# A change to a kernel

A Trainium2 kernel in raw Bass. Each change is traced through the code before it is run; then its result is given, and at the end why.

## The inputs

From the reference program:

~~~python
D_MODEL = 1024
BATCH = 1
SEQ = 1024
DEPTH = 1
D_MIX = D_MODEL
POOL_WIDTH = D_MIX // 4
POOL_WINDOWS = (2, 4, 8, 16)
N_POOL_GROUPS = len(POOL_WINDOWS)
POOL_GROUP_DIM = POOL_WIDTH // N_POOL_GROUPS
SSD_WIDTH = D_MIX - POOL_WIDTH
SSD_HEAD_DIM = 64
SSD_HEADS = SSD_WIDTH // SSD_HEAD_DIM
SSD_GROUPS = 4
SSD_HEADS_PER_GROUP = SSD_HEADS // SSD_GROUPS
SSD_STATE = 128
SSD_CONV = 4
SSD_CHUNK = 128
SSD_CONV_DIM = SSD_WIDTH + 2 * SSD_GROUPS * SSD_STATE
IN_PROJ_DIM = POOL_WIDTH + SSD_WIDTH + SSD_CONV_DIM + SSD_HEADS
N_EXPERT_GROUPS = 4
EXPERTS_PER_GROUP = 8
N_EXPERTS = N_EXPERT_GROUPS * EXPERTS_PER_GROUP
TOP_K = 2
EXPERT_FF = 512
MOE_BLOCK = 128
NORM_EPS = 1e-6
N_MIXERS = 4
HEAD_DIM = 64
N_Q_HEADS = D_MODEL // HEAD_DIM
N_KV_HEADS = 4
GQA_GROUP = N_Q_HEADS // N_KV_HEADS
ATTN_Q_DIM = N_Q_HEADS * HEAD_DIM
ATTN_KV_DIM = N_KV_HEADS * HEAD_DIM
ATTN_IN_DIM = ATTN_Q_DIM + 2 * ATTN_KV_DIM
SWA_WINDOW = 128
SWA_BLOCK = 128
MOBA_BLOCK = 256
def setup_inputs(seed=0):
    out = dict(first_inputs(seed))
    for name, value in second_inputs(seed + 1).items():
        if name != "x":
            out[name + "_2"] = value
    return out
def setup_inputs(seed=0):
    import zlib
    import numpy as np
    out = dict(_drawn_inputs(seed))
    spreads = {}
    factors = {'b_group': 6.06,
     'b_router': 4.984,
     'norm_mix_2': 5.799,
     'norm_ffn_2': 4.076,
     'swa_sinks_2': 31.464}
    for name, (base, spread) in spreads.items():
        noise = np.random.default_rng([zlib.crc32(name.encode()), seed]).standard_normal(out[name].shape)
        drawn = base * np.exp(spread * noise) if base else spread * noise
        out[name] = __import__('jax').numpy.asarray(drawn.astype(out[name].dtype))
    for name, factor in factors.items():
        out[name] = (out[name] * factor).astype(out[name].dtype)
    return out
~~~

## The kernel

This version passes the check below. Parts that the changes do not touch are left out, as marked.

~~~python
from contextlib import ExitStack, contextmanager
import concourse.bass as bass
from concourse import mybir
import numpy as np
ALU = mybir.AluOpType
ACT = mybir.ActivationFunctionType
AX = mybir.AxisListType
F32 = mybir.dt.float32
F32R = mybir.dt.float32r
I32 = mybir.dt.int32
P = 128
T = 1024
D = 1024
KT = D // P
# ... lines 15 to 17 left out
EARLY = 2
CONV = 4
HEADS, HD, GROUPS, STATE = 12, 64, 4, 128
HPG = HEADS // GROUPS
CH = 128
NCH = T // CH
EG, EPG = 4, 8
NE = EG * EPG
FF = 512
TOK = 32
CT = P // TOK
EARLY = 3
NGRP = -(-(2 * T // TOK + NE - 1) // CT)
NTAB = NGRP * CT + CT
# ... lines 32 to 37 stand in the diff
Q_HEADS, KV_HEADS = 16, 4
FFT = 2816 // P
FF_DOWN, FF_LAST = 4, 6
ORDER = (4, 5, 6, 7, 0, 1, 2, 3)
EPS = 1e-6
BIG = 3.0e38
ROUND = 1.5 * 2.0 ** 23
MOD_FIRST = 6
CREDIT = 400
FIRST = ((0, 0), (0, 1), (0, 2), (0, 3), (0, 4), (1, 0), (1, 1), (1, 2), (1, 3), (1, 4)) + tuple((h, k) for k in range(5, KT) for h in range(2))
LAG = 4
COLS = {}
_at = 0
for _n, _w in (("b_ada", 48), ("conv_w", CONV_T * CONV), ("conv_b", CONV_T), ("d_skip", SSD_T),
# ... lines 52 to 54 left out
    COLS[_n] = slice(_at, _at + _w)
    _at += _w
NCOLS = _at
CONSTS = {}
_at = 0
for _n, _w in (("ident", P), ("ones", P), ("upto", P), ("pool_first", 32), ("pool_inv", 2), ("before", P),
               ("iota8", 8), ("iota128", P), ("group_steps", NGRP), ("tokid", NT),
               ("prio", NE), ("rank_at", NE)):
    CONSTS[_n] = slice(_at, _at + _w)
    _at += _w
NCONST, NEARLY = _at, CONSTS["before"].start
class Lane:
# ... lines 67 to 70 left out
    def start(self, eng):
        self.e = eng
        eng.sem_inc(self.sem, CREDIT)
# ... lines 74 to 76 left out
    def __call__(self, ins, name=None):
# ... lines 78 to 98 left out
class Stage:
    def __init__(self, nc, name, counts, marks):
        self.nc, self.name, self.counts, self.marks = nc, name, counts, marks
        self.ctx, self.sems, self.open = ExitStack(), [], False
# ... lines 103 to 108 left out
    def __exit__(self, *a):
        self.ctx.close()
    def sb(self, name, shape, dt=F32):
        return self.ctx.enter_context(self.nc.sbuf_tensor(f"{self.name}_{name}", shape, dt))
    def ps(self, name, shape, dt=F32):
        return self.ctx.enter_context(self.nc.psum_tensor(f"{self.name}_{name}", shape, dt))
    def sem(self, name):
        self.sems.append(self.ctx.enter_context(self.nc.semaphore(f"{self.name}_{name}")))
# ... lines 117 to 124 left out
class Steps:
# ... lines 126 to 128 left out
    def start(self, e, eng):
        for n in self.owner[eng]:
            e.sem_inc(self.sem[n], self.lead)
    def done(self, ins, name):
        ins.then_inc(self.sem[name], 1)
    def skip(self, e, name):
        e.sem_inc(self.sem[name], 1)
    def wait(self, e, name, step):
        e.wait_ge(self.sem[name], step + (self.lead + 1))
class Gemm:
    def __init__(self, st, kt=KT, psum=True, given=None, name="w"):
# ... lines 140 to 148 left out
        self.s_loaded = [st.sem(f"{name}_loaded{b}") for b in range(2)]
# ... lines 150 to 153 left out
    def load(self, sp, i, base, b, src, kt=KT):
        sp.wait_ge(self.s_split, 2 * i + (base + b + 1))
        sp.dma_start(self.raw[:, b, 0:kt * P], src).then_inc(self.s_loaded[b], 16)
    def split(self, pool, i, base, b, kt=KT):
        raw, hi, lo = (x[:, b, 0:kt * P] for x in (self.raw, self.hi, self.lo))
        pool.wait_ge(self.s_loaded[b], 16 * i + 16 * (base // 2 + 1))
        pool.wait_ge(self.s_mult, 2 * i + (base + b + 1))
        pool.nop(nofuse=True)
# ... lines 162 to 164 left out
    def first(self, sp=None, by=None, srcs=()):
        for b in range(2):
            if sp:
                sp.dma_start(self.raw[:, b, :], srcs[b]).then_inc(self.s_loaded[b], 16)
            if by:
                if b == 0:
                    by.sem_inc(self.s_split, 2)
                by.wait_ge(self.s_loaded[b], 16)
                by.nop(nofuse=True)
                by.tensor_copy(self.hi[:, b, :], self.raw[:, b, :]).then_inc(self.s_first, 1)
                by.wait_ge(self.s_first, b + 1)
                by.tensor_tensor(self.lo[:, b, :], self.raw[:, b, :], self.hi[:, b, :].bitcast(F32), ALU.subtract).then_inc(self.s_split, 1)
    def after_first(self, pool):
        pool.wait_ge(self.s_split, 4)
        pool.sem_inc(self.s_hi, 2)
    def mult(self, pe, i, base, b, xh, xl, kt=KT, hs=(0, HALF), before=None, to=None):
        pe.wait_ge(self.s_split, 2 * i + (base + b + 3))
        pe.wait_ge(self.s_emptied, 2 * i + (base + b + 1))
        for h in hs:
            o = self.acc[b][:, h:h + HALF] if to is None else self.acc[b][:, to:to + HALF]
            for k in range(kt):
                if before and h == hs[0]:
                    before(k)
                for t, (w, x) in enumerate(((self.hi, xh), (self.hi, xl), (self.lo, xh))):
# ... lines 189 to 197 left out
class PerPair:
    def __init__(self, st, name, per=1):
        self.sem, self.per = st.sem("p_" + name), per
    def start(self, e):
        e.sem_inc(self.sem, 2 * self.per)
# ... lines 203 to 215 left out
class Kernel:
    def __init__(self, nc, ins, out, counts, marks):
        self.nc, self.ins, self.out, self.counts, self.marks = nc, ins, out, counts, marks
# ... lines 219 to 227 left out
    def build(self, upto=None):
        nc = self.nc
        with ExitStack() as ctx:
            sb = lambda n, s, d=F32: ctx.enter_context(nc.sbuf_tensor(n, s, d))
# ... lines 232 to 236 left out
            self.x = sb("x_res", [P, KT, T])
            x_at = nc.sbuf_base - 4 * KT * T
            self.s_xout = ctx.enter_context(nc.semaphore("x_out"))
            self.xt_dram = nc.dram_tensor("xt_scratch", (P, KT, T), F32).ap()
            self.acs_dram = nc.dram_tensor("acs_scratch", (NCH, HEADS, CH), F32).ap()
            self.h_dram = nc.dram_tensor("h_scratch", (T, D), F32).ap()
            self.xs_dram = nc.dram_tensor("xs_scratch", (KT // 2, P, T), F32).ap()
            self.blk_dram = nc.dram_tensor("blk_scratch", (8, 7, P, HALF), F32).ap()
            self.a_dram = nc.dram_tensor("a_scratch", (FF_LAST, P, T), F32).ap()
            self.y_dram = nc.dram_tensor("y_scratch", (NGRP * P, D), F32).ap()
            with nc.sbuf_tensor("xh_mix", [P, KT, T], F32R) as self.xh, nc.sbuf_tensor("xl_mix", [P, KT, T], F32R) as self.xl:
# ... lines 248 to 257 stand in the diff
            with self.weights:
                self.weights.sb("room", [P, FF // P // 2 + RING, 2 * D])
                self.wup = self.places[:, 0:KT // 2, :].rearrange("p a (b d) -> p (a b) d", b=2)
                self.wdown = self.places[:, KT // 2:NPAIR, :].rearrange("p a (b d) -> p (a b) d", b=2)
                self.xg, self.idx = self.weights.sb("xg", [P, D]), self.weights.sb("idx", [P, 1], I32)
                self.s_idx, self.s_g = self.weights.sem("idx"), self.weights.sem("gathered")
                self.gate2 = self.weights.sb("gate2", [P, YW])
# ... lines 265 to 271 stand in the diff
    def col(self, name, k=0, n=1):
        a = COLS[name].start + k
        return self.cols[:, a:a + n]
    def const(self, name, rows=P):
        at = CONSTS[name]
        if at.start >= NEARLY:
            return self.late[0:rows, at.start - NEARLY:at.stop - NEARLY]
        return self.consts[0:rows, at]
    def rstd(self, st, sq_sum, total, rstd, name="rstd", after=None):
        def pe(e):
            after(e)
# ... lines 283 to 285 left out
        def dve(e):
            st.wait(e, st.pe, name + "_sum")
            st.dve(e.tensor_scalar(rstd[:, :], total[:, :], 1.0 / D, EPS, ALU.mult, ALU.add))
# ... lines 289 to 294 left out
    def scale_split(self, st, rstd, scale, shift, tmp, rstd_name):
        lanes = {0: st.dve, 1: st.dve if shift is not None else st.pool}
        def lo(e, k):
            st.wait(e, st.act, f"hi{k}")
            hi, out, t = self.xh[:, k, :].bitcast(F32), self.xl[:, k, :], tmp[:, k % 4, :]
            if shift is None:
                ins = e.tensor_tensor(out, t, hi, ALU.subtract)
            else:
                ins = e.scalar_tensor_tensor(out, t, shift[:, k:k + 1], hi, ALU.add, ALU.subtract)
# ... lines 304 to 345 left out
    def modulation(self, st, wa, silu_c, s_wa, first, trips, per=3):
        s_ada = st.sem("ada")
        def load(e, i):
            for k in range(per):
                e.wait_ge(s_ada, per * i + (k + 1))
                e.dma_start(wa[k], self.ins["w_ada"][per * i + (first + k)]).then_inc(s_wa[k], 16)
        def dve(e, i):
            for k in range(per):
                e.wait_ge(s_wa[k], 16 * i + 16)
                e.scalar_tensor_tensor(wa[k], wa[k], 1.0, silu_c[:, :], ALU.mult, ALU.mult,
                                       accum_out=self.mod[:, bass.ds(per * i + (first + k), 1)]).then_inc(s_ada, 1)
        def finish(e):
            e.wait_ge(s_ada, per + per * trips)
            ts = slice(first, 48)
            b = self.cols[:, COLS["b_ada"].start + first:COLS["b_ada"].start + 48]
            st.dve(e.tensor_tensor(self.mod[:, ts], self.mod[:, ts], b, ALU.add))
            st.dve.settle()
            one = slice(8, 16) if first == 0 else slice(32, 40)
            st.dve(e.tensor_scalar(self.mod[:, one], self.mod[:, one], 1.0, None, ALU.add), "mod")
        return load, dve, finish, s_ada
    def mixer_in(self):
        ins, nc = self.ins, self.nc
# ... lines 368 to 371 left out
        self.xbc = self.keep.enter_context(nc.sbuf_tensor("xbc", [P, CONV_T, T], F32))
        self.dt_tok, self.acs_tok = (self.keep.enter_context(nc.sbuf_tensor(n, [P, NCH * HEADS], F32)) for n in ("dt_tok", "acs_tok"))
        x = self.x
        order = [t for k in range(KT) for t in (KT + k, k)] + [2 * KT, 2 * KT + 1, 46, 47]
        with self.stage("in") as st:
            g = Gemm(st)
            raw = st.sb("raw", [P, 2, PAD + T])
# ... lines 379 to 382 left out
            wa_own = st.sb("wa", [P, D])
# ... lines 384 to 387 left out
            silu_c, rbc, junk = wrk[:, 1, 0:D], wrk[:, 0, 0:T], self.acc_sq
# ... lines 389 to 394 left out
            halves = [slice(h * HALF, (h + 1) * HALF) for h in range(2)]
# ... lines 396 to 400 left out
            W = ins["w_in"]
# ... lines 402 to 406 left out
            with st.block() as blk:
                @blk.sync
                def _(e):
# ... lines 410 to 415 left out
                    def weights(b):
                        e.dma_start(g.raw[:, b, :], W[b]).then_inc(g.s_loaded[b], 16)
# ... lines 418 to 434 left out
                    for b in range(2):
                        g.load(e, 0, 2, b, W[2 + b])
                    st.wait(e, st.act, f"raw{NT - 1}")
                    e.dma_start(self.xt_dram, x[:, :, :]).then_inc(self.s_xout, 16)
                    e.wait_ge(self.s_xout, 16)
                    st.wait(e, st.dve, "scaled%d%d" % FIRST[-1])
                    with e.Fori(0, N_SILU) as i:
                        g.load(e, i, 4, 0, W[2 * i + 4])
                        ada_load(e, i)
                        g.load(e, i, 4, 1, W[2 * i + 5])
                    e.dma_start(wpool[:, :, :], ins["w_pool"]).then_inc(s_wp, 16)
                    for n in range(4 + 2 * N_SILU, LAST - 1):
                        g.load(e, 0, *side(n), W[n])
# ... lines 448 to 450 left out
                    g.load(e, 0, *side(LAST - 1), W[LAST - 1])
                    e.wait_ge(s_acs, 16)
                @blk.gpsimd
                def _(e):
                    st.pool.start(e)
                    g.first(by=e)
# ... lines 457 to 463 left out
                def _(e):
                    st.pe.start(e)
                    e.sem_inc(g.s_mult, 2)
# ... lines 467 to 478 left out
                    def product(b, h, k):
                        for t, (w, v) in enumerate(((g.hi, self.xh), (g.hi, self.xl), (g.lo, self.xh))):
# ... lines 481 to 503 left out
                    with e.Fori(0, N_SILU - 1) as i:
                        for b in range(2):
                            g.mult(e, i, 2, b, self.xh, self.xl)
                    for n in range(CONV_T, U + 1):
                        g.mult(e, 0, *side(n), self.xh, self.xl)
# ... lines 509 to 515 left out
                    g.mult(e, 0, *side(U + 1), self.xh, self.xl)
# ... lines 517 to 524 left out
                    for j in range(POOL_T):
                        g.mult(e, 0, *side(V + j), self.xh, self.xl)
# ... lines 527 to 535 left out
                    for n in range(V + POOL_T, LAST):
                        g.mult(e, 0, *side(n), self.xh, self.xl)
                @blk.scalar
                def _(e):
# ... lines 540 to 552 left out
                    def roots(q):
                        st.wait(e, st.dve, f"inv{q}")
                        c = slice(NB * q, NB * q + NB)
# ... lines 556 to 639 left out
                def _(e):
                    st.dve.start(e)
                    e.sem_inc(g.s_emptied, 2)
                    e.sem_inc(s_ada, 4)
                    st.dve(e.memset(raw[:, :, 0:PAD], 0.0), "zeros")
                    e.wait_ge(s_cols, 32)
                    ones = slice(KT, 2 * KT)
# ... lines 647 to 654 left out
                    def inverse(q):
                        c = slice(NB * q, NB * q + NB)
                        st.wait(e, st.act, f"sq{NB * q + NB - 1}")
                        st.dve(e.tensor_scalar(root[:, c], sums[:, c], 1.0 / D, EPS, ALU.mult, ALU.add))
# ... lines 659 to 664 left out
                    def biased(k):
                        e.wait_ge(s_first_ada, 2 * k + 2)
                        c = slice(k, KT + k + 1, KT)
# ... lines 668 to 674 left out
                    def low(n):
                        h, k = FIRST[n]
                        st.wait(e, st.act, f"hi{h}{k}")
                        st.dve(e.scalar_tensor_tensor(self.xl[:, k, halves[h]], tmp[n % 4], self.mod[:, k:k + 1],
# ... lines 679 to 761 left out
                    for j in range(POOL_T):
# ... lines 763 to 775 left out
                        for half, src in ((0, s), (1, r)):
                            rows = slice(64 * half, 64 * half + 64)
                            first = self.consts[rows, CONSTS["pool_first"].start + 16 * j:CONSTS["pool_first"].start + 16 * j + 16]
# ... lines 779 to 789 left out
    def ssd(self):
        ins, xbc, zs = self.ins, self.xbc, self.zs
        keep = lambda n, shape: self.keep.enter_context(self.nc.sbuf_tensor(n, shape, F32))
        self.member, self.member_t, self.w_first = keep("member", [P, SSD_T, 32]), keep("member_t", [P, SSD_T, P]), keep("w_first", [P, 2, D])
        self.s_member, self.s_w_first = (self.keep.enter_context(self.nc.semaphore(n)) for n in ("member_loaded", "w_first_loaded"))
        with self.stage("ssd") as st:
# ... lines 796 to 824 left out
            with st.block() as blk:
# ... lines 826 to 856 left out
                def _(e):
# ... lines 858 to 873 left out
                    def outputs(c):
# ... lines 875 to 879 left out
                        for w, x, last in ((xdt, m[b], False), (state, ce[c % 3], True)):
                            wait(e, "ce" if last else "m", c)
# ... lines 882 to 992 left out
    def mixer_out(self):
        x, acc, ins = self.x, self.acc_sq, self.ins
        xbc, zs, Q = self.xbc, self.zs, T // 4
        R = EG + NE
        with self.stage("mixout") as st:
# ... lines 998 to 1008 left out
            first = [(h, k) for k in range(KT) for h in range(2)]
            halves = [slice(h * HALF, (h + 1) * HALF) for h in range(2)]
            y = lambda h, j: xbc[:, SSD_T + j, halves[h]]
            with st.block() as blk:
                @blk.sync
                def _(e):
                    for b in range(2):
                        e.sem_inc(g.s_loaded[b], 16)
# ... lines 1017 to 1022 left out
                    for n in range(IN_MIXER):
# ... lines 1024 to 1030 left out
                        e.dma_start(self.raw[:, self.place(o, p), :], self.expert_pair(o, p)).then_inc(self.s_w[p], 16)
# ... lines 1032 to 1046 left out
                def _(e):
                    st.pe.start(e)
                    e.sem_inc(g.s_mult, 2)
# ... lines 1050 to 1104 left out
                def _(e):
# ... lines 1106 to 1112 left out
                    e.dma_start(x[:, :, :], self.xt_dram).then_inc(s_x, 16)
# ... lines 1114 to 1116 left out
                    for k in range(KT):
# ... lines 1118 to 1121 left out
                        e.dma_start(self.xt_dram[:, k, :], x[:, k, :]).then_inc(self.s_spill, 16)
                @blk.vector
                def _(e):
                    st.dve.start(e)
                    e.sem_inc(g.s_emptied, 2)
                    e.sem_inc(g.s_split, 2)
# ... lines 1128 to 1136 left out
                    def low(h, j):
                        st.wait(e, st.act, f"hi{h}{j}")
                        st.dve(e.tensor_tensor(self.xl[:, POOL_T + j, halves[h]], y(h, j), self.xh[:, POOL_T + j, halves[h]].bitcast(F32), ALU.subtract), f"lo{h}{j}")
# ... lines 1140 to 1170 left out
    def route(self):
        ins, nc, x = self.ins, self.nc, self.x
        R, NB = EG + NE, NGRP + 2
        with self.stage("route") as st:
            HBUF, HELD = 6, RING + 2
            HTOK = RING_AT - HBUF // 2
            htok = lambda t: self.raw[:, HTOK + t % HBUF // 2, t % 2 * D:(t % 2 + 1) * D]
# ... lines 1178 to 1181 left out
            turned = [st.ps(f"turned{b}", [P, D]) for b in range(2)]
# ... lines 1183 to 1188 left out
            W = {}
            def buf(name, *shape):
                n = int(np.prod(shape))
                if name not in W and n >= P and taken["at"] + n <= FF // P * D:
                    W[name] = spare[:, taken["at"]:taken["at"] + n]
                    taken["at"] += n
                elif name not in W:
                    W[name] = st.sb(name, [P, n])
                a = W[name][:, 0:n]
# ... lines 1198 to 1211 left out
            with st.block() as blk:
                @blk.sync
                def _(e):
                    e.dma_start(self.late[:, :], ins["consts"][:, NEARLY:NCONST]).then_inc(s_late, 16)
                    for n in range(IN_MIXER, RING + AHEAD):
                        o, p = n // NPAIR, n % NPAIR
                        at = self.place(o, p)
# ... lines 1219 to 1223 left out
                        if n >= RING:
                            e.wait_ge(self.s_copied[n - RING], 2)
# ... lines 1226 to 1230 left out
                    e.wait_ge(self.s_spill, 16 * KT)
                @blk.gpsimd
                def _(e):
# ... lines 1234 to 1236 left out
                    st.pool(e.tensor_copy(before_r, self.const("before")), "exact")
# ... lines 1238 to 1245 left out
                    e.indirect_dma_start(out=self.xg[:, :], out_offset=None, in_=self.h_dram,
                                         in_offset=bass.IndirectOffsetOnAxis(ap=self.idx[:, 0:1], axis=0)).then_inc(self.s_g, 16)
# ... lines 1248 to 1297 left out
                def _(e):
# ... lines 1299 to 1316 left out
                    e.wait_ge(self.s_spill, 16 * KT)
                    for p in range(NPAIR):
# ... lines 1319 to 1321 left out
                        e.activation(self.places[:, p, :], self.raw[:, self.place(0, p), :], ACT.Copy).then_inc(self.s_copied[p], 2)
                @blk.vector
                def _(e):
# ... lines 1325 to 1345 left out
                    do(e.tensor_scalar(root[:, :], small[:, 0:NT], 1.0 / D, EPS, ALU.mult, ALU.add))
# ... lines 1347 to 1410 left out
                    for k in range(2):
                        c = slice(k * NT, (k + 1) * NT)
# ... lines 1413 to 1415 left out
                    first = buf("first", NE)
                    do(e.scalar_tensor_tensor(first, start, 1.0, end, ALU.add, ALU.min))
                    do(e.tensor_scalar(first, first, 1.0, None, ALU.max))
                    do(e.tensor_copy(self.copied_at[:, :], first))
# ... lines 1420 to 1431 left out
                    do(e.tensor_scalar(turns, row, float(NPAIR) / RING, (RING_AT + 0.5) / RING - 0.5, ALU.mult, ALU.add))
                    do(e.tensor_scalar(turns, turns, ROUND, -ROUND, ALU.add, ALU.add))
                    do(e.tensor_scalar(ring, row, float(NPAIR), float(NPAIR + RING_AT), ALU.mult, ALU.add))
                    do(e.scalar_tensor_tensor(ring, turns, -float(RING), ring, ALU.mult, ALU.add))
# ... lines 1436 to 1446 left out
    def place(self, o, p):
        return (NPAIR * o + p + RING_AT) % RING
# ... lines 1449 to 1451 left out
    def experts(self):
        raw, s_w = self.raw, self.s_w
# ... lines 1454 to 1456 left out
        with self.stage("moe") as st:
            wup, wdown = self.wup, self.wdown
            xg, idx, s_idx, s_g = self.xg, self.idx, self.s_idx, self.s_g
# ... lines 1460 to 1464 left out
            xturn = st.ps("xturn", [P, D])
            s_copied = self.s_copied
            s_upfree, s_downfree = st.sem("up_free"), st.sem("down_free")
# ... lines 1468 to 1474 left out
            def landed(code, t, n):
                at = code % CODE + t // 2
                return self.places[:, bass.ds((at // (NPAIR + RING) * NPAIR + at) % (NPAIR + RING), 1), D * (t % 2):D * (t % 2 + n)].rearrange("p a d -> p (a d)")
            flat = lambda w, t, n: w[:, t:t + n, :].rearrange("p t d -> p (t d)")
            rows = lambda j: slice(TOK * j, TOK * (j + 1))
            def copy_up(e, k, v, pieces, o, then=lambda: None):
                for n_, (t, n) in enumerate(pieces):
                    e.wait_ge(s_w[t // 2], o // CODE * 16 + 16)
                    e.wait_ge(s_upfree, KT * v + (t + n))
                    e.nop(nofuse=True)
                    to, src = flat(wup, t, n), landed(o, t, n)
                    m = e.activation(to, src, ACT.Copy) if k == "act" else e.tensor_copy(to, src)
                    m.then_inc(s_copied[t // 2], n)
                    if n_ == 0:
                        then()
            def copy_down(e, k, v, o):
# ... lines 1491 to 1493 left out
                e.nop(nofuse=True)
                to, src = flat(wdown, t - KT, n), landed(o, t, n)
                m = e.activation(to, src, ACT.Copy) if k == "act" else e.tensor_copy(to, src)
                m.then_inc(s_copied[t // 2], n)
# ... lines 1498 to 1508 left out
            def copy_x_last(e, g):
                e.wait_ge(s_xt["act"], g + 1)
                e.nop(nofuse=True)
# ... lines 1512 to 1516 left out
            def send(e, g, j):
                e.nop(nofuse=True)
                e.wait_ge(s_yout, CT * g + (CT + 2))
                e.nop(nofuse=True)
                e.wait_ge(s_sent[j], 16 * g + 32)
                e.nop(nofuse=True)
# ... lines 1523 to 1525 left out
            with st.block() as blk:
                @blk.sync
                def _(e):
                    def load(x, p, was, gone, source):
                        e.wait_ge(s_copied[was], 2 * gone)
                        e.nop(nofuse=True)
                        e.wait_ge(s_w[p], 16 * x)
                        at = self.place(x, p)
                        dst = raw[:, at, :] if isinstance(at, int) else raw[:, bass.ds(at, 1), :].rearrange("p o d -> p (o d)")
                        e.dma_start(dst, self.expert_pair(source, p)).then_inc(s_w[p], 16)
                    def copied(x):
                        return e.value_load(self.copied_at[0:1, x:x + 1] if isinstance(x, int) else self.copied_at[0:1, bass.ds(x, 1)], min_val=1, max_val=NTAB)
                    source = e.value_load(self.order[0:1, EARLY:EARLY + 1], min_val=0, max_val=NE - 1)
                    load(EARLY, NPAIR - 1, 0, copied(1), source)
                    with e.Fori(1, NE - 3) as i:
                        gone = copied(i)
                        source = e.value_load(self.order[0:1, bass.ds(i + 3, 1)], min_val=0, max_val=NE - 1)
                        for p in range(NPAIR - 1):
# ... lines 1544 to 1557 stand in the diff
                def _(e):
                    def gather(g):
                        e.nop(nofuse=True)
                        e.tensor_copy(idx[:, :], self.rows[:, g:g + 1] if isinstance(g, int) else self.rows[:, bass.ds(g, 1)]).then_inc(s_idx, 1)
                        e.wait_ge(s_idx, g + 1)
                        e.nop(nofuse=True)
                        e.indirect_dma_start(out=xg[:, :], out_offset=None, in_=self.h_dram,
                                             in_offset=bass.IndirectOffsetOnAxis(ap=idx[:, 0:1], axis=0)).then_inc(s_g, 16)
                    n = ngroups(e)
                    e.wait_ge(s_g, 16)
                    e.wait_ge(s_xturn, 1)
                    gather(1)
                    e.wait_ge(s_g, 32)
                    e.wait_ge(s_xturn, 2)
                    gather(2)
                    with e.Fori(0, NGRP - 1) as i:
                        with e.If(i + 1 < n):
                            e.wait_ge(s_g, 16 * i + 48)
                            e.wait_ge(s_xturn, i + 3)
                            gather(i + 3)
                    e.wait_ge(s_g, 16 * n + 32)
                @blk.tensor
                def _(e):
                    n = ngroups(e)
                    e.sem_inc(s_upfree, KT)
                    e.sem_inc(s_downfree, FF // P)
                    def turn_x(g):
                        e.wait_ge(s_g, 16 * g + 16)
# ... lines 1586 to 1588 left out
                    def up(v, u, g):
                        if u == CT - 1:
                            e.wait_ge(s_xtlast, g + 1)
                        for t in range(KT):
                            if t % 2 == 0:
                                e.wait_ge(s_copied[t // 2], 2 * v + 2)
# ... lines 1595 to 1600 left out
                            m.then_inc(s_upfree, 1)
                    def down(v, u, order=tuple(range(FF // P))):
                        e.wait_ge(s_at, v + 2)
                        e.wait_ge(s_yout, v + 1)
                        for t in order:
                            if t % 2 == 0:
                                e.wait_ge(s_copied[(t + KT) // 2], 2 * v + 2)
# ... lines 1608 to 1611 left out
                    def group(g, unit, first=False):
                        e.wait_ge(s_xt["act"], g + 1)
                        e.wait_ge(s_xt["dve"], g + 1)
                        for u in range(CT):
                            up(unit(u), u, g)
                            if u or not first:
# ... lines 1618 to 1626 left out
                def _(e):
                    n = ngroups(e)
                    e.preload_act_table(ACT.Silu)
                    for j in range(CT):
                        e.sem_inc(s_sent[j], 32)
                    def silu(v, u):
                        e.wait_ge(s_at, v + 1)
                        e.wait_ge(s_upfree, KT * v + 2 * KT)
                        e.nop(nofuse=True)
                        e.activation(act_[:, :], hu[u % 2][:, 0:FW], ACT.Silu).then_inc(s_silu, 1)
                    def group(g, unit, first=False):
                        x = {} if first else {-1: expert(e, unit(-1))}
                        x[0] = expert(e, unit(0))
                        for u in range(CT):
                            if u or not first:
                                silu(unit(u - 1), (u - 1) % CT)
                                copy_up(e, "act", unit(u), LATE_ACT, x[u])
                                if u != 1 or not first:
# ... lines 1645 to 1653 left out
                            if not first:
# ... lines 1655 to 1667 left out
                    e.nop(nofuse=True)
                @blk.vector
                def _(e):
                    n = ngroups(e)
                    e.sem_inc(s_yout, 2)
                    e.sem_inc(s_at, 1)
# ... lines 1674 to 1676 left out
                    def turn_a(v):
                        e.wait_ge(s_act, v + 1)
                        e.wait_ge(s_downfree, FF // P * v + FF // P)
                        e.nop(nofuse=True)
                        e.transpose(at[:, :], act_[:, :]).then_inc(s_at, 1)
                    def y_out(v, u, g):
# ... lines 1683 to 1686 left out
                        e.nop(nofuse=True)
# ... lines 1688 to 1690 left out
                    def group(g, unit, first=False):
                        x = {} if first else {-1: expert(e, unit(-1))}
                        for u in range(CT):
                            if u or not first:
                                gated(unit(u - 1), (u - 1) % CT)
                                if u != 1 or not first:
# ... lines 1697 to 1700 left out
                            if u >= 2 or not first:
# ... lines 1702 to 1709 left out
                            if u == 0 and not first:
# ... lines 1711 to 1723 left out
                    y_out(CT * n + (CT - 1), CT - 1, n)
    def middle(self):
        x, ins = self.x, self.ins
        self.keep = ExitStack()
        QKV = (Q_HEADS + 2 * KV_HEADS) * HD // P
        HT = NT // 2
        self.qkv_at = self.nc.sbuf_base
        self.qkv = self.keep.enter_context(self.nc.sbuf_tensor("qkv", [P, QKV, T], F32))
        sq = self.sq_mid = self.keep.enter_context(self.nc.sbuf_tensor("sq_mid", [P, 2, KT * P], F32))
        self.dist = sq[:, 0, 0:4 * P].rearrange("p (w k) -> p w k", w=2)
        self.s_dist = self.keep.enter_context(self.nc.semaphore("dist_loaded"))
# ... lines 1735 to 1740 stand in the diff
            weigh = self.w_route[:, :, 0:TOK]
            squared = [sq[:, 0, :], sq[:, 1, :], rows[1][:, :, :].rearrange("p r t -> p (r t)"), self.acc_sq[:, :]]
            squared += [*squared[0:3], ys(0, NT - 1)]
            small, root, fold = st.sb("small", [P, 2, 2 * HT]), st.sb("root", [P, 2, 2 * HT]), st.sb("fold", [P, KT])
            diag = st.sb("diag", [P, HT, P])
            turned = [st.ps(f"turned{b}", [P, D]) for b in range(2)]
            sums, spread = st.ps("sums", [P, HALF]), st.ps("spread", [P, HALF])
            chunks = lambda a: a.rearrange("p (t i) -> p t i", i=TOK)
            s_g = [st.sem(f"g{n}") for n in range(NT)]
            t3 = lambda a: a.rearrange("p (k t) -> p k t", k=KT)
            tokens = lambda n: slice(n * P, (n + 1) * P)
            half = lambda h: slice(HALF * h, HALF * (h + 1))
            W = ins["w_qkv"]
# ... lines 1754 to 1760 stand in the diff
                    with e.Fori(0, QKV // 2) as i:
                        for b in range(2):
                            g.load(e, i, QKV, b, W[2 * i + b])
                    st.wait(e, st.pe, "sums1")
                    e.dma_start(self.dist, ins["dist"]).then_inc(self.s_dist, 16)
                @blk.gpsimd
                def _(e):
                    def gather(n):
                        if n >= HT + 2:
                            st.wait(e, st.pe, f"turned{n - 2}")
                        for k in range(2):
                            at = n + NT * k
                            e.indirect_dma_start(out=ys(k, n), out_offset=None, in_=self.y_dram,
                                                 in_offset=bass.IndirectOffsetOnAxis(ap=self.slots[:, at:at + 1], axis=0)).then_inc(s_g[n], 16)
# ... lines 1775 to 1788 left out
                def _(e):
                    st.pe.start(e)
                    e.sem_inc(g.s_mult, 2)
# ... lines 1792 to 1798 left out
                    def square_sums(h):
                        st.wait(e, st.dve, "weigh")
                        st.wait(e, st.act, f"sq{HT * h + HT - 1}")
                        for k in range(KT):
                            for t in range(HT):
                                m = e.matmul(sums[TOK * t:TOK * (t + 1), P * h:P * (h + 1)], weigh[:, k, :], squared[HT * h + t][:, k * P:(k + 1) * P],
                                             start=(k == 0), stop=(k == KT - 1), tile_position=(0, TOK * t))
                        st.pe(m, f"sums{h}")
                    def spread_rows(h, r):
# ... lines 1808 to 1812 left out
                        for c in range(HT):
                            o = spread[:, :].rearrange("p (t c i) -> p t c i", c=HT, i=TOK)[:, :, c, :]
                            m = e.matmul(o, self.const("ones"), chunks(diag[:, c, :]), start=True, stop=True)
                        st.pe(m, f"spread{h}{r}")
                    def product(h, j, before=None):
                        g.mult(e, j // 2, QKV * h, j % 2, self.xh, self.xl, hs=(HALF * h,), before=before, to=0)
# ... lines 1819 to 1851 left out
                def _(e):
                    st.act.start(e)
                    e.preload_act_table(ACT.Sqrt)
                    def scale(n):
                        e.wait_ge(s_g[n], 32)
                        y = ys(0, n)
                        st.act(e.activation(y, y, ACT.Copy, scale=self.gates[:, n:n + 1]), f"scaled{n}")
                    def square(n):
                        st.wait(e, st.dve, f"x{n}")
                        if n >= HT:
                            st.wait(e, st.pe, "sums0")
                        st.act(e.activation(t3(squared[n]), x[:, :, tokens(n)], ACT.Square), f"sq{n}")
                    def high(h, ks):
                        if h == 0 and 0 in ks:
                            st.wait(e, st.dve, "fold")
                            st.wait(e, st.dve, f"x{HT - 1}")
# ... lines 1868 to 1875 left out
                    for n in range(HT):
                        scale(n)
                    for n in range(HT - 1):
                        square(n)
                    high(0, range(KT))
                    square(HT - 1)
# ... lines 1882 to 1898 left out
                def _(e):
                    st.dve.start(e)
                    e.sem_inc(g.s_emptied, 2)
                    g.first(by=e)
# ... lines 1903 to 1915 left out
                    def low(h, ks):
                        for k in ks:
                            st.wait(e, st.act, f"hi{h}{k}")
                            st.dve(e.scalar_tensor_tensor(self.xl[:, k, half(h)], x[:, k, half(h)], fold[:, k:k + 1],
                                                          self.xh[:, k, half(h)].bitcast(F32), ALU.mult, ALU.subtract), f"lo{h}{k}")
                    def squares(h):
# ... lines 1922 to 1927 left out
                        one, two = small[:, h, 0:HT], small[:, h, HT:]
                        st.dve(e.tensor_scalar(one, both[:, 0, :], 1.0 / D, EPS, ALU.mult, ALU.add))
# ... lines 1930 to 1932 left out
                        st.dve(e.scalar_tensor_tensor(two, both[:, 1, :], 1.0 / D, one, ALU.mult, ALU.mult))
# ... lines 1934 to 1939 left out
                    def diagonals(h, r):
# ... lines 1941 to 1943 left out
                        for t in range(HT):
                            at = HT * r + t
# ... lines 1946 to 1958 left out
                    e.wait_ge(self.s_spill, 16 * (KT + KT // 2))
                    for n in range(HT):
                        if n < HT - 1:
# ... lines 1962 to 1964 left out
                    mix(HT)
# ... lines 1966 to 1968 left out
                    for j in range(HT):
                        if j:
                            mix(HT + j)
                        evict(0, j)
                        add(HT + j)
# ... lines 1974 to 1991 left out
    def attention(self):
# ... lines 1993 to 1995 left out
        with self.stage("att") as st:
# ... lines 1997 to 2004 left out
            front = [self.nc.alloc_sbuf_tensor_at(f"ff_{n}", [P, 2, KT * P], d, offset=self.qkv_at + 8 * KT * P * i)
# ... lines 2006 to 2014 left out
            cols = lambda n: slice(n * P, (n + 1) * P)
            keys = lambda n: slice(0 if n else P, 2 * P)
            seen = lambda n: slice(max(n - 1, 0) * P, (n + 1) * P)
            windows = lambda n: (0, 1) if n else (1,)
            heads = lambda a: a.rearrange("p (h k) -> p h k", h=G4)
            half = lambda j: slice(64 * (j % 2), 64 * (j % 2) + 64)
            pair = lambda u: slice(2 * (u % 2), 2 * (u % 2) + 2)
            rest = lambda n: slice(HALF * windows(n)[0], 2 * HALF)
            def both(u):
                return [(j, 4 * (u // 2) + j) for j in (2 * (u % 2), 2 * (u % 2) + 1)]
            with st.block() as blk:
                @blk.sync
                def _(e):
                    wait(e, "scores", NU - 1)
                    for b in range(2):
                        e.dma_start(g.raw[:, b, :], self.ins["swa_w_out"][b]).then_inc(g.s_loaded[b], 16)
                @blk.gpsimd
                def _(e):
                    start(e, "pool")
                    self.clear_sems(e)
                    for u in range(NU):
                        for j, g in both(u):
                            wait(e, "rden", g)
                            e.nop(nofuse=True)
# ... lines 2039 to 2041 left out
                def _(e):
# ... lines 2043 to 2079 left out
                    def first_product(ks):
# ... lines 2081 to 2084 left out
                        for k in ks:
                            for t, (w, x) in enumerate(((g.hi, self.xh), (g.hi, self.xl), (g.lo, self.xh))):
# ... lines 2087 to 2104 left out
                def _(e):
                    start(e, "act")
                    e.preload_act_table(ACT.Exp)
                    def exps(u, i):
                        n, (j, g) = u // 2, both(u)[i]
                        wait(e, "shift", u)
                        if i == 0:
                            e.activation(esink[:, pair(u), :], esink[:, pair(u), :], ACT.Exp)
# ... lines 2113 to 2120 left out
                    def high(u):
                        wait(e, "pv", u)
                        x = slice(G4 * (u % 2), G4 * (u % 2) + G4)
# ... lines 2124 to 2139 left out
                def _(e):
# ... lines 2141 to 2152 left out
                    def shift(u):
                        wait(e, "scored", both(u)[1][1])
                        done(e.scalar_tensor_tensor(neg[:, pair(u), :], mx[:, pair(u), :], -1.0, nsink[:, pair(u), :], ALU.mult, ALU.min), "neg")
                        wait(e, "neg", u)
                        done(e.tensor_tensor(esink[:, pair(u), :], neg[:, pair(u), :], nsink[:, pair(u), :], ALU.subtract), "shift")
# ... lines 2158 to 2167 left out
                    def low(u):
                        wait(e, "o_hi", u)
                        x = slice(G4 * (u % 2), G4 * (u % 2) + G4)
                        done(e.tensor_tensor(self.xl[:, x, cols(u // 2)], heads(op[:, u % 2 * HALF:u % 2 * HALF + HALF]),
                                             self.xh[:, x, cols(u // 2)].bitcast(F32), ALU.subtract), "o_lo")
                    def split(b):
                        e.wait_ge(g.s_loaded[b], 16)
                        e.nop(nofuse=True)
# ... lines 2176 to 2205 left out
    def tail(self):
        x, acc_sq, ins = self.x, self.acc_sq, self.ins
        xh, xl = self.xh, self.xl
        HT, K2, NPR, NDN = NT // 2, KT // 2, FFT, 2 * FF_DOWN
        A, B = slice(0, HALF), slice(HALF, T)
        with self.ff as st:
# ... lines 2212 to 2239 left out
            up, down, last, outw = ins["w_up"], ins["w_down"], ins["w_last"], ins["swa_w_out"]
# ... lines 2241 to 2259 left out
            with st.block() as blk:
                @blk.sync
                def _(e):
                    for h in range(2):
                        for s in range(2):
                            e.sem_inc(s_stored[h][s], 16)
                    for b in s_mixed:
                        e.sem_inc(s_mixed[b], 16)
# ... lines 2268 to 2375 left out
                    for b in range(2):
                        e.wait_ge(s_o[b], 16 * HT)
                @blk.gpsimd
                def _(e):
                    st.pool.start(e)
                    w_lo.start(e)
                    e.sem_inc(gd.s_split, 2)
# ... lines 2383 to 2406 left out
                def _(e):
                    st.pe.start(e)
                    prod.start(e)
                    e.sem_inc(g.s_mult, 2)
                    e.sem_inc(gd.s_mult, 2)
# ... lines 2412 to 2532 left out
                def _(e):
# ... lines 2534 to 2630 left out
                    def pair(q, s):
# ... lines 2632 to 2707 left out
                def _(e):
# ... lines 2709 to 2711 left out
                    e.sem_inc(g.s_emptied, 2)
                    e.sem_inc(gd.s_emptied, 2)
# ... lines 2714 to 2718 left out
                    e.sem_inc(g.s_split, 2)
# ... lines 2720 to 2837 left out
                    def pair(q, s, cornered=False, mix=True, between=lambda n: None):
# ... lines 2839 to 2940 left out
def layout(a):
# ... lines 2942 to 2944 left out
    first = a["w_in"][0]
# ... lines 2946 to 2983 left out
    place = [r if r < EARLY else EARLY + (8 * (r - EARLY) + 7) % (NE - EARLY) for r in range(NE)]
# ... lines 2985 to 3007 left out
        "w_qkv": tiles(wqkv),
# ... lines 3009 to 3013 left out
def program(nc, shapes, counts):
    ins = {k: nc.dram_tensor(f"in_{k}", s, F32, kind="ExternalInput").ap() for k, s in shapes.items()}
# ... lines 3016 to 3030 left out
~~~

## The check

Each version is built for the chip and then run in the instruction-level simulator with its race detector on. The run must end, and the outputs must be finite and agree with the reference within bounds. A version can fail by a data race, a semaphore race, a deadlock, NaN or inf, wrong values, a read of memory that it has not written, or a refusal by the build. The simulator fills memory that was never written with NaN and refuses most reads of bytes that still belong to an earlier tile.

## Change 1, to the kernel above

~~~diff
--- before.py
+++ after.py
@@ -32,6 +32,7 @@
 UT = KT + FF // P
 NPAIR, RING, CODE = UT // 2, 17, 32
 RING_AT = 6
+W_PLACE, X_PLACE = 13, 2
 IN_MIXER = 10
 AHEAD = 6
 FW, YW = FF // CT, D // CT
@@ -248,10 +249,14 @@
                 self.mixer_in()
                 self.ssd()
                 self.s_spill = ctx.enter_context(nc.semaphore("x_spilled"))
+                self.s_wqkv = [ctx.enter_context(nc.semaphore(f"w_qkv{b}")) for b in range(2)]
                 self.weights = self.stage("moew")
                 self.s_w = [self.weights.sem(f"w{p}") for p in range(UT // 2)]
                 self.s_copied = [self.weights.sem(f"copied{p}") for p in range(NPAIR)]
                 self.places = nc.alloc_sbuf_tensor_at("places", [P, NPAIR + RING, 2 * D], F32, offset=x_at)
+                at_place = lambda p: x_at + 8 * D * (NPAIR + p)
+                self.x_late = nc.alloc_sbuf_tensor_at("x_late", [P, KT, T], F32, offset=at_place(X_PLACE))
+                self.w_early = nc.alloc_sbuf_tensor_at("w_early", [P, 2, KT * P], F32, offset=at_place(W_PLACE))
                 self.hot_r = nc.alloc_sbuf_tensor_at("hot_r", [P, FF // P * D], F32R, offset=x_at + 4 * KT * D)
                 self.raw = self.places[:, NPAIR:, :]
                 self.mixer_out()
@@ -265,7 +270,9 @@
                 self.route()
                 self.experts()
             self.xh = sb("xh", [P, KT, T], F32R)
-            self.xl = sb("xl", [P, KT, T], F32R)
+            sb("x_room", [P, KT, T])
+            self.x = self.x_late
+            self.xl = nc.alloc_sbuf_tensor_at("xl", [P, KT, T], F32R, offset=x_at)
             self.middle()
             self.attention()
             self.tail()
@@ -1544,14 +1551,18 @@
                             load(i + 3, p, p + 1, gone, source)
                         load(i + 3, NPAIR - 1, 0, copied(i + 1), source)
                     n = ngroups(e)
-                    for p in (0, 2, 1, 3):
+                    def left(c):
+                        x, p = c // NPAIR, c % NPAIR
+                        gone = copied(x)
+                        e.wait_ge(s_copied[p], 2 * gone)
                         e.nop(nofuse=True)
-                        e.wait_ge(s_copied[p], 2 * CT * n + (2 * (CT + 1) - (p == KT // 2 - 1)))
-                        if p == KT // 2 - 1:
-                            e.nop(nofuse=True)
-                            e.wait_ge(s_upfree, KT * CT * n + KT * (CT + 1))
-                        pair = slice(2 * p, 2 * p + 2)
-                        e.dma_start(self.x[:, pair, :], self.xt_dram[:, pair, :]).then_inc(self.s_spill, 16)
+                    last = NE * NPAIR
+                    left(last - RING + (W_PLACE - self.place(0, last)) % RING)
+                    for b in range(2):
+                        e.dma_start(self.w_early[:, b, :], self.ins["w_qkv"][b]).then_inc(self.s_wqkv[b], 16)
+                    for k in range(KT // 2):
+                        left(last - RING + (X_PLACE + k - self.place(0, last)) % RING)
+                        e.dma_start(self.x_late[:, 2 * k:2 * k + 2, :], self.xt_dram[:, 2 * k:2 * k + 2, :]).then_inc(self.s_spill, 16)
                     for j in range(CT // 2):
                         send(e, n, j)
                 @blk.gpsimd
@@ -1735,6 +1746,7 @@
         with self.stage("mid") as st:
             g = Gemm(st, psum=False)
             g.acc = [st.ps(f"acc{b}", [P, HALF]) for b in range(2)]
+            g.raw = self.w_early
             later = [st.sb(f"y{k}", [P, 2, D]) for k in range(2)]
             ys = lambda k, n: self.qkv[:, QKV - 2 * HT + 2 * n + k, :] if n < HT else later[k][:, n % 2, :]
             rows = [self.acc_sq[:, :].rearrange("p (r t) -> p r t", r=2), st.sb("rows1", [P, 2, HALF])]
@@ -1754,7 +1766,10 @@
             with st.block() as blk:
                 @blk.sync
                 def _(e):
-                    g.first(sp=e, srcs=[W[b] for b in range(2)])
+                    for b in range(2):
+                        e.wait_ge(self.s_wqkv[b], 16)
+                        e.sem_inc(g.s_loaded[b], 16)
+                    e.wait_ge(s_g[HT - 1], 32)
                     with e.Fori(0, QKV // 2 - 1) as i:
                         for b in range(2):
                             g.load(e, i, 2, b, W[2 * i + (2 + b)])
~~~

### Trace

1. Hunks in order.
- H1: constants `W_PLACE, X_PLACE = 13, 2`.
- H2: semaphores `s_wqkv[0..1]`; tensors `x_late` [P,8,1024] at ring place 2 and `w_early` [P,2,1024] at ring place 13, both aliasing `places`.
- H3: `x_room` reserved; `self.x` becomes `x_late`; `xl` moves to `x_at`.
- H4: in `experts`, SP loses the waits on `s_copied[p]` and `s_upfree`, gains `left(c)`, two `w_qkv` loads into `w_early` (`s_wqkv`), and four reloads into `x_late` (`s_spill`).
- H5: `g.raw = self.w_early` in `middle`.
- H6: SP in `middle` replaces `g.first(sp=e)` by waits on `s_wqkv`, increments of `s_loaded`, and a wait `s_g[HT - 1] >= 32`.

2. Layout. FF // P = 4, UT = 12, NPAIR = 6, RING = 17. One row of `places` is 2·1024·4 = 8192 bytes = `8 * D`. `x_late` is 32768 bytes, rows 8..11, ring places 2..5; reload k writes ring place 2+k. `w_early` is 8192 bytes, row 19, ring place 13. `wup` is rows 0..3, `wdown` rows 4..5. Neither new tensor overlaps them.

3. `places` spans 23 rows, 188416 bytes from `x_at`: `x_res` (4 rows) plus `room` (2 + 17 = 19 rows). After `with self.weights` closes, allocation restarts near `x_at` + 32768; exactly there if nothing else stays allocated after `x_res`. Then `xh` takes rows 4..7, and `x_room` takes rows 8..11, which is `x_late`. The new `xl` takes rows 0..3, the old `x_res`. Total space is unchanged, since `x_room` replaces `xl`.

4. What lies on `w_early` during `middle`? `qkv` is [P,12,1024], QKV = 24·64/128 = 12, 49152 bytes, rows 12..17. `sq_mid` is 8192 bytes, row 18. Row 19 is the first allocation of stage "mid", made in `Gemm(st, psum=False)`. If that first allocation is `raw` (shape [P,2,1024], 8192 bytes), `w_early` is exactly the Gemm's own raw buffer. The allocation order in `Gemm.__init__` is left out; the size matches.

5. `left` indices. last = 32·6 = 192; `place(0, 192)` = 198 % 17 = 11. For W: 175 + (13 − 11) % 17 = 177, so x = 29, p = 3. Check: (177 + 6) % 17 = 183 − 170 = 13. The next user of that place would be 194 > 191, so 177 is the last pair loaded there. For X: k = 0 gives 175 + (2 − 11) % 17 = 183 (x 30, p 3; 189 % 17 = 2); k = 1 gives 184 (30, 4); k = 2 gives 185 (30, 5); k = 3 gives 186 (31, 0; 192 % 17 = 5). All are the final occupants.

6. Does the `left` wait follow the existing convention? In the loop, `load(i + 3, p, p + 1, gone, source)` writes pair c = 6(i+3)+p; the earlier occupant is c − 17 = 6i + p + 1, that is expert i, pair p+1, waited by `s_copied[p + 1] >= 2 * copied(i)`. For p = 5: c − 17 = 6(i+1), matching `load(i + 3, 5, 0, copied(i + 1))`. `left` waits `s_copied[p] >= 2 * copied(x)` for (x, p), the same rule. Pairs 177 and 183..186 were loaded in trips i = 26 to 28. x is a Python int, so `copied_at[0:1, x:x + 1]` lies within 32 columns.

7. Is the earlier DMA into that place complete? `copy_up` waits `s_w[t // 2] >= o // CODE * 16 + 16` before copying, so a copy of a used expert follows its load. An expert with no tokens has `first = max(min(start + 1, end), 1)` = end, and may never be copied. The existing `load` has a second wait, `e.wait_ge(s_w[p], 16 * x)`, but that orders loads on semaphore p, not the occupant at c − 17, which has pair p+1. `left` has no `s_w` wait. If experts 29, 30 or 31 in `order` are empty, their load could still be in flight when SP issues the new DMA into the same place, and the Trainium skill, "DMA: Bandwidth & Descriptors", states that two DMAs on one queue are not ordered.

8. How far does that reach? Trip 28 waits `s_w[p] >= 16·31` for every p, so all loads of experts up to 30 have landed before `left`. That closes 177, 183, 184 and 185. Pair 186 (expert 31, p 0) is issued in trip 28 and nothing on SP waits for `s_w[0] >= 512`. It is ordered before reload k = 3 only through `s_copied[0] >= 2 * copied(31)`, and only if that count includes a copy that waited for expert 31's load.

9. Is expert 31 copied? 2048 assignments over 32 experts need not reach every expert, so empty experts are possible. The order is built from `prio` and `rank_at` in lines left out. If rank 31 is empty, end equals the number of used units; padding units up to CT·n + CT copy from whatever code the left-out table gives them. Two sub-questions arise: whether padding units re-read expert 31's place after `copied(31)`, and whether later units of a multi-unit expert re-read the ring. For the second, `landed` maps the code either into the ring or onto rows below NPAIR, consistent with a self-copy after the first unit; the ring loads depend on it. The table lines are left out, so neither is decided from the print.

10. Removed waits. The old waits protected `wup` (rows 0..3) against the reload of x. That region now gets `xl`, first written by DVE `low` in `middle`, a later block. The `s_spill` count still rises by 4·16, and DVE waits `16 * (KT + KT // 2)` = 192 before using x, now under `x_late`, the name the DMA wrote. `xh` over `wdown` is as before.

11. `middle` semaphores. SP waits `s_wqkv[b] >= 16`, one DMA per semaphore, then adds 16 to `s_loaded[b]`. DVE `g.first(by=e)` waits `s_loaded[b] >= 16`, reads `w_early[:, b]`, and raises `s_split` to 3, then 4. `g.load(e, 0, 2, b)` waits `s_split >= 3 + b` before overwriting, then takes `s_loaded[b]` to 32. The counts equal the old ones. `mixer_out` already uses `sem_inc(g.s_loaded[b], 16)` followed by DMA increments; the next increment here is ordered after DVE's wait through `s_split`.

12. New wait `s_g[HT - 1] >= 32`: HT = 4, `gather(3)` has no wait on PE since 3 < HT + 2, and its two DMAs give 32. No weight load is needed for it; the surrounding lines are left out, but ACT waits the same value in `scale(3)`. No cycle appears. The w_qkv DMAs are fp32 to fp32 on SP, legal.

13. Later stages use `self.x`, `self.xl` by name; `front` sits at `qkv_at`, unchanged. Uses of fixed offsets in `tail` are left out.

14. Weighing. No fault is certain. The riskiest new access is reload k = 3 into ring place 5, closed by `e.wait_ge(s_copied[p], 2 * gone)` in `left` provided expert 31 is copied; with an empty last expert it would race with that load. The forecast is a pass, with a data race as the nearest alternative.

Verdict before the run: it passes the check (chance of passing: 57 in 100).

### Result

The version passed the check. It also gave the right result on a Trainium2 chip.

## Why change 1 passed

A near version read memory that it had not written, or went out of bounds:

~~~text
RuntimeError: Attempt to read data for sbuf tensor mid_w_raw (id: 112) accessed memory that's potentially conflicting with
  - places_2705 (line 256, 
~~~

From that version to this one:

~~~diff
--- before.py
+++ after.py
@@ -255,4 +255,7 @@
                 self.s_copied = [self.weights.sem(f"copied{p}") for p in range(NPAIR)]
                 self.places = nc.alloc_sbuf_tensor_at("places", [P, NPAIR + RING, 2 * D], F32, offset=x_at)
+                at_place = lambda p: x_at + 8 * D * (NPAIR + p)
+                self.x_late = nc.alloc_sbuf_tensor_at("x_late", [P, KT, T], F32, offset=at_place(X_PLACE))
+                self.w_early = nc.alloc_sbuf_tensor_at("w_early", [P, 2, KT * P], F32, offset=at_place(W_PLACE))
                 self.hot_r = nc.alloc_sbuf_tensor_at("hot_r", [P, FF // P * D], F32R, offset=x_at + 4 * KT * D)
                 self.raw = self.places[:, NPAIR:, :]
@@ -268,5 +271,6 @@
                 self.experts()
             self.xh = sb("xh", [P, KT, T], F32R)
-            self.x = sb("x_late", [P, KT, T])
+            sb("x_room", [P, KT, T])
+            self.x = self.x_late
             self.xl = nc.alloc_sbuf_tensor_at("xl", [P, KT, T], F32R, offset=x_at)
             self.middle()
@@ -1556,8 +1560,8 @@
                     left(last - RING + (W_PLACE - self.place(0, last)) % RING)
                     for b in range(2):
-                        e.dma_start(raw[:, W_PLACE, D * b:D * (b + 1)], self.ins["w_qkv"][b]).then_inc(self.s_wqkv[b], 16)
+                        e.dma_start(self.w_early[:, b, :], self.ins["w_qkv"][b]).then_inc(self.s_wqkv[b], 16)
                     for k in range(KT // 2):
                         left(last - RING + (X_PLACE + k - self.place(0, last)) % RING)
-                        e.dma_start(raw[:, X_PLACE + k, :].rearrange("p (a t) -> p a t", a=2), self.xt_dram[:, 2 * k:2 * k + 2, :]).then_inc(self.s_spill, 16)
+                        e.dma_start(self.x_late[:, 2 * k:2 * k + 2, :], self.xt_dram[:, 2 * k:2 * k + 2, :]).then_inc(self.s_spill, 16)
                     for j in range(CT // 2):
                         send(e, n, j)
@@ -1743,4 +1747,5 @@
             g = Gemm(st, psum=False)
             g.acc = [st.ps(f"acc{b}", [P, HALF]) for b in range(2)]
+            g.raw = self.w_early
             later = [st.sb(f"y{k}", [P, 2, D]) for k in range(2)]
             ys = lambda k, n: self.qkv[:, QKV - 2 * HT + 2 * n + k, :] if n < HT else later[k][:, n % 2, :]
~~~

The early loads write ring places 13 and 2..5 during `experts`, and `middle` reads those bytes later. The weak point is the name under which they are written and read.

The near version wrote through `raw[:, W_PLACE, D * b:D * (b + 1)]`, a view of `places`. `g.first(by=e)` then read the Gemm's own buffer, `mid_w_raw`, which SP no longer loads first. The message names that pair: `mid_w_raw` against `places_2705`. The rule is the simulator's: it refuses a read of bytes that still belong to an earlier tile. In the original kernel `g.first(sp=e, ...)` wrote `mid_w_raw` before that read.

The passing version writes `self.w_early[:, b, :]`, and `g.raw = self.w_early` makes the reader use the same tensor. `self.x = self.x_late` does the same for x, with `x_room` holding its 32768 bytes. The near version's `sb("x_late", ...)` would likely have been refused too (not run).

Ordering comes from `e.wait_ge(s_copied[p], 2 * gone)` in `left` for pairs 177 and 183..186, from `s_wqkv[b] >= 16` forwarded to `s_loaded[b]`, and from `s_spill >= 192`. The message shows the two tensors overlap. Whether the near version's bytes would have been right on a chip is not run.

The trace in hindsight. Step 7 is too wide: by the waits that step 8 quotes, the loads of experts 29 and 30 have landed before `left`, so of the pairs concerned only 186 (expert 31) could still be in flight. Steps 5, 6 and 11 carried the ordering, and step 10 checked writer and reader names for `x_late`. Step 11 has DVE reading `w_early`, but never names `g.raw = self.w_early` as the line that avoids the refused read; step 14 ranked reload k = 3 above it.

Steps 3, 4, 9, 12 and 13 rested on left-out lines. The near message supports step 4 in part: `mid_w_raw` overlaps `places`, but the printed message does not say at which row. The pass settles space, deadlock and offsets. The doubt of steps 8 and 9 about an empty expert 31 is settled only for these inputs; other routing is not run.

To carry over. When a load is moved into an earlier stage and lands in aliased SBUF, check that the later reader uses the same tensor that the DMA wrote, not a newly allocated one over the same bytes. Check also that the last occupant's consumer is waited for before the overwrite.
